# A change to a kernel

A Trainium2 kernel in raw Bass. Each change is traced through the code before it is run; then its result is given, and at the end why.

## The inputs

From the reference program:

~~~python
D_MODEL = 1024
BATCH = 1
SEQ = 256
DEPTH = 2
N_MIXERS = 4
HEAD_DIM = 64
N_HEADS = D_MODEL // HEAD_DIM
ROT_DIM = HEAD_DIM // 4
ROPE_THETA = 500000.0
Q_BLOCK = 128
DIL_CONFIGS = ((128, 1), (512, 4), (2048, 16))
N_HEADS_DIL = 8
DIL_GROUP_WIDTH = N_HEADS_DIL * HEAD_DIM
DIL_IN_WIDTH = len(DIL_CONFIGS) * 3 * DIL_GROUP_WIDTH
IDX_HEADS = 8
IDX_DIM = 64
TOPK_TOKENS = 256
DSA_IN_WIDTH = 3 * D_MODEL + IDX_HEADS * IDX_DIM + IDX_DIM + IDX_HEADS
MOBA_BLOCK = 256
MOBA_TOPK = 3
MOBA_Q_CHUNK = 32
D_FF = 4 * D_MODEL
PLE_DIM = 256
EPS = 1e-6
GRID_W = 64
CTX_LEN = 256
ROPE_THETA_2 = 10000.0
N_MOD = 6
MLA_HEADS = 8
MLA_NOPE = 64
MLA_ROPE = 32
MLA_V = 64
MLA_Q_RANK = 384
MLA_KV_RANK = 256
POOL_WINDOWS = (2, 4, 8, 16)
POOL_WIDTH = 512
POOL_GROUP = POOL_WIDTH // len(POOL_WINDOWS)
MIX0_IN = MLA_Q_RANK + MLA_KV_RANK + MLA_ROPE + POOL_WIDTH
MIX0_OUT = MLA_HEADS * MLA_V + POOL_WIDTH
GQA_HEADS = 8
GQA_KV_HEADS = 2
GQA_HEAD_DIM = 128
D_FF_2 = 2816
CONV_W = 3
def setup_inputs(seed=0):
    out = dict(first_inputs(seed))
    for name, value in second_inputs(seed + 1).items():
        if name != "x":
            out[name + "_2"] = value
    return out
def setup_inputs(seed=0):
    import zlib
    import numpy as np
    out = dict(_drawn_inputs(seed))
    spreads = {}
    factors = {'g_ple': 7.303,
     'ctx_2': 2.94,
     'b_mod_2': 2.848,
     'mla_g_q_2': 8.0,
     'mla_g_kv_2': 8.0,
     'pool_scale_2': 6.97,
     'gqa_g_q_2': 8.0,
     'gqa_g_k_2': 8.0,
     'ffn_conv_b_2': 8.0}
    for name, (base, spread) in spreads.items():
        noise = np.random.default_rng([zlib.crc32(name.encode()), seed]).standard_normal(out[name].shape)
        drawn = base * np.exp(spread * noise) if base else spread * noise
        out[name] = __import__('jax').numpy.asarray(drawn.astype(out[name].dtype))
    for name, factor in factors.items():
        out[name] = (out[name] * factor).astype(out[name].dtype)
    return out
~~~

## The kernel

This version passes the check below. Parts that the changes do not touch are left out, as marked.

~~~python
from contextlib import ExitStack
import concourse.bass as bass
import numpy as np
from concourse import mybir
F32 = mybir.dt.float32
F32R = mybir.dt.float32r
I32 = mybir.dt.int32
ALU = mybir.AluOpType
ACT = mybir.ActivationFunctionType
AX = mybir.AxisListType
P = 128
D = 1024
S = 256
T2 = 2 * S
KD = D // P
# ... lines 16 to 19 left out
HEADS, HD = 16, 64
# ... lines 21 to 27 left out
SLOT = 2048
RAW = 3
SPLIT = 3
# ... lines 31 to 78 left out
class Counting:
    def __init__(self, noted):
        self.noted, self.seen, self.count, self.engine, self.sems = noted, {}, {}, {}, {}
        self.last = {}
    def raised(self, engine, family, key=None, by=1):
# ... lines 84 to 86 left out
        self.last[engine] = (family, self.count[family])
        return by
    def note(self, family, key):
        self.seen[family, key] = self.count[family]
    def end(self, engine, i):
        self.seen["end", (engine, i)] = self.last.get(engine)
    def after(self, family, key=None):
        return self.noted[family, key] if self.noted else 1
    def after_phase(self, engine, i):
        last = self.noted["end", (engine, i)] if self.noted else None
        return (self.sems[last[0]], last[1]) if last else None
# ... lines 98 to 104 stand in the diff
        for f in FAMILIES:
            C.sems[f] = ctx.enter_context(nc.semaphore(f))
        landed = [ctx.enter_context(nc.semaphore(f"landed{i}")) for i in range(RAW)]
        loaded = {n: ctx.enter_context(nc.semaphore(f"loaded_{n}")) for n in ("squares", "rows", "freq", "pos", "x", "arena", "p")}
# ... lines 109 to 115 left out
        whi = sb("whi", [P, SPLIT, SLOT], F32R)
        wlo = sb("wlo", [P, SPLIT, SLOT], F32R)
        h = sb("h", [P, KD, T2])
        uh = sb("uh", [P, KD, T2], F32R)
        ul = sb("ul", [P, KD, T2], F32R)
# ... lines 121 to 137 left out
        ps = ctx.enter_context(nc.psum_tensor("ps", [P, 8, 512], F32))
        def arena(name, shape, off, dt=F32):
            n = int(np.prod(shape[1:])) * 4
            assert off + n <= 65536, (name, off + n)
            return nc.alloc_sbuf_tensor_at(name, shape, dt, offset=HH0 + off)
        K = 1024
        rows = arena("rows", [P, 4, P], 0)
        xin = arena("xin", [P, 4, D], 4 * K)
# ... lines 146 to 167 left out
        qm = arena("qm", [P, 8, T2], 0)
        km = arena("km", [P, 8, T2], 16 * K)
        vm = arena("vm", [P, 4, 512], 32 * K)
        kr = arena("kr", [P, T2], 62 * K)
        ropem = arena("ropem", [P, 2, S], 40 * K)
        ch = arena("ch", [P, 5, T2], 42 * K, F32R)
        cl = arena("cl", [P, 5, T2], 52 * K, F32R)
        qg = arena("qg", [P, 8, S], 0)
# ... lines 176 to 184 stand in the diff
        cacc = arena("cacc", [P, 2, 512], 24 * K)
        csil = arena("csil", [P, 2, 512], 28 * K)
        def hid(buf, t, T):
            return buf[:, t * T:(t + 1) * T]
        chunks = []
        phases = []
        def linear(name, W, nk, cols, T, kind, mode="T", m=P, xin=("u", 0), kmax=8, tok0=0, k0=0, split=True, last=None):
            job = dict(kind="linear", name=name, evac=kind, T=T, mode=mode, m=m, x=xin, tok0=tok0, groups=[])
            for g, (c0, nc_) in enumerate(cols):
                grp = []
                nparts = -(-nk // kmax)
                sizes = [nk // nparts + (1 if i < nk % nparts else 0) for i in range(nparts)]
                a = 0
                for kn in sizes:
                    ck = dict(job=job, g=g, k=a, kn=kn, C=nc_, src=W[(k0 + a) * P:(k0 + a + kn) * P, c0:c0 + nc_],
                              r=len(chunks), first=a == 0, last=a + kn == nk)
                    assert kn * nc_ <= SLOT
                    chunks.append(ck)
                    grp.append(ck)
                    a += kn
                job["groups"].append(grp)
            phases.append(job)
            return job
        def phase(kind, **kw):
            phases.append(dict(kind=kind, **kw))
        def pairs(c0, n, w=256):
            return [(c0 + j, w) for j in range(0, n, w)]
        phase("init")
        for l in range(2):
# ... lines 214 to 222 left out
            else:
                Wi = A["w_in_dil"][0]
                for g in range(3):
                    linear(f"dil_qk{g}", Wi, 8, pairs(g * 1536, 1024), S, "qk2")
                    linear(f"dil_v{g}", Wi, 8, pairs(g * 1536 + 1024, 512), S, "v", mode="V")
                phase("softmax", what="dil")
                linear("dil_out", A["w_out_dil"][0], 4, pairs(0, D), S, "y")
            phases[-1].update(stat="y")
            phase("join", T=S, stat="h", gain=("g_mix_post", l))
            phase("apply", src="h", n=8, T=S, gain=("g_ffn_pre", l))
            linear(f"ff_in{l}", A["w_ff_in"][l], 8, pairs(0, DFF), S, "relu2")
            linear(f"ff_out{l}", A["w_ff_out"][l], 32, pairs(0, D), S, "y", xin=("h", 0))
# ... lines 235 to 242 stand in the diff
            if l == 0:
                phase("stats", src="h", n=8, T=T2, D=D)
            phase("apply", src="h", n=8, T=T2, mod=(l, 0))
            if l == 0:
                Wi = A["mix0_w_in_2"][0]
                linear("mix_p", Wi, 8, pairs(672, 512), T2, "mixp")
                linear("mix_c", Wi, 8, [(0, 256), (256, 256), (512, 160)], T2, "mixc")
# ... lines 250 to 312 left out
        splits = [c for c in chunks if "s" in c]
        for p in phases:
            before = phases[p["i"] - 1] if p["i"] else None
            p["barrier"] = True
# ... lines 317 to 329 stand in the diff
                p["barrier"] = False
            elif p["name"] == "uk":
                p["fed"] = lambda k, b=before["i"] - 1: (b, 3 + k)
                p["barrier"] = False
            elif p["name"] == "uv":
                p["barrier"] = False
            elif before["kind"] == "linear" and before["evac"] == "relu2":
                p["fed"] = lambda k, b=before["i"]: (b, k // 2)
                p["barrier"] = False
            elif before["kind"] == "linear" and before["evac"] == "conv":
                p["fed"] = lambda k, b=before["i"]: (b, k // 2 * 2 + 1, k % 2)
                p["barrier"] = False
            elif before["kind"] == "linear" and p["x"][0] == "u" and not before.get("stat"):
                p["barrier"] = False
        gi = 0
        for p in phases:
            if p["kind"] == "linear":
                for g in p["groups"]:
# ... lines 348 to 354 stand in the diff
                for g in p["groups"]:
                    group_sem[g[0]["gi"]] = "group_read_v" if p["evac"] in VREADS else "group_read_s"
        def late_splits(p):
# ... lines 358 to 364 stand in the diff
            while i >= 0 and phases[i]["kind"] != "linear":
                i -= 1
            return late_splits(phases[i])[1] if i >= 0 else []
        def tokens(p):
            return slice(p.get("tok0", 0), p.get("tok0", 0) + p["T"])
# ... lines 370 to 387 left out
        def operand(p, k, T, hi):
            name, off = p["x"]
            t = tokens(p)
            if name == "u":
# ... lines 392 to 400 stand in the diff
        def segs(T):
            return [(s, slice(s * S, (s + 1) * S)) for s in range(T // S)]
        def softmax_units(what):
            units = []
            if what == "dil":
                for pair in range(4):
                    for q in range(2):
                        for hd in (2 * pair, 2 * pair + 1):
# ... lines 409 to 415 left out
                            units.append(dict(prod=prod, W=3 * nk * P, mask=(0 if q == 0 else 384), vals=vals,
                                              scale=HD ** -0.5, rows=(o, o + 64), pair=pair, q=q, opair=pair, col=q * P))
# ... lines 418 to 458 left out
        def at(family, key=None):
            return C.sems[family], C.after(family, key)
        def ended(i):
            return [v for v in (C.after_phase(e, i - 1) for e in ENGINES) if v] if i and phases[i]["barrier"] else []
# ... lines 463 to 465 left out
        def _(sp):
            with nc.allow_non_contiguous_dma(reason="small"):
# ... lines 468 to 478 left out
                for l in range(2):
                    sp.dma_start(rows[0:66, 1 + l, :], A["ffn_conv_w_2"][l].rearrange("j (k p) -> (j k) p", p=P)).then_inc(loaded["rows"], 16)
                    sp.dma_start(rows[66:88, 1 + l, :], A["ffn_conv_b_2"][l:l + 1].rearrange("a (k p) -> (a k) p", p=P)).then_inc(loaded["rows"], 16)
                sp.dma_start(rows[0:96, 3, :], row(A["b_mod_2"])).then_inc(loaded["rows"], 16)
                for c in chunks:
                    r = c["r"]
                    if r >= RAW:
                        o = chunks[r - RAW]
                        if "s" in o:
                            sp.wait_ge(*at("weights_low", o["s"]))
                        else:
                            sp.wait_ge(*at("weights_used", ("mod", o["r"])))
                    dst = raw[:, r % RAW, 0:c["kn"] * c["C"]].rearrange("p (k c) -> p k c", k=c["kn"])
                    sp.dma_start(dst, c["src"].rearrange("(k p) c -> p k c", p=P)).then_inc(landed[r % RAW], 16)
                sp.wait_ge(*at("turned_copied", (phases[-1]["i"], 7)))
                for t in range(2):
                    sp.dma_start(out[0].rearrange("(t p) d -> p t d", p=P)[:, t, :], xin[:, t, :]).then_inc(stored, 16)
                sp.wait_ge(stored, 32)
        n_arena = [0]
        for p in phases:
            if p.get("name") == "dil_qk0":
                p["loads"] = [(masks[:, :], A["const_masks"])]
            if p.get("name") == "gqa_q":
# ... lines 502 to 509 stand in the diff
        @block.tensor
        def _(pe):
            def up(family, key=None):
                return C.sems[family], C.raised("tensor", family, key)
            def mm(out_, lhsT, rhs, start, stop):
                return pe.matmul(out_, lhsT, rhs, start=start, stop=stop, skip_group_check=True)
# ... lines 516 to 523 left out
            def swap_pending():
                while pending:
                    q, g = pending.pop()
                    tile, perm, _, _, r = rotation(q, g)
                    pe.wait_ge(*at("group_read_s", ("group", q["groups"][g][0]["gi"])))
                    if swaps[0] >= 2:
                        pe.wait_ge(*at("rotated", swaps[0] - 2))
                    if q["evac"] in ("qg", "kg"):
# ... lines 532 to 534 left out
                        else:
                            pe.wait_ge(*at("rotated", swaps[0] - 1))
                            mm(ps[:, 6, :], ones, sq[:, 0, :], True, True)
                            last = mm(ps[:, 7, :], ones, sq[:, 1, :], True, True)
                        last.then_inc(*up("stat_summed", ("head", swaps[0])))
                    mm(ps[0:r, 4 + swaps[0] % 2, :].rearrange("p (t c) -> p t c", t=2)[:, 0:tile.shape[1], :], perm, tile, True, True).then_inc(
                        *up("swapped", swaps[0]))
                    swaps[0] += 1
            swaps = [0]
            def linear_pe(p):
# ... lines 545 to 551 stand in the diff
                        A_ = acc(c, T)
                        if p["mode"] == "T":
                            tiles = [(j, j * p["m"], p["m"]) for j in range(c["C"] // p["m"])]
                            if c["C"] == 160:
                                tiles = [(0, 0, P), (1, 64, 96)]
                            if p["evac"] == "poolw":
# ... lines 558 to 561 left out
                            for (j, c0, m), k in steps:
                                kk = c["k"] + k
                                if g == 0 and j == 0 and p["fed"]:
                                    pe.wait_ge(*at("operand_low", p["fed"](kk)))
# ... lines 566 to 572 left out
                        else:
                            nt = T // P
                            for t in range(nt):
                                b, col = (t, 0) if nt == 2 else (t // 2, (t % 2) * 256)
                                o = ps[:, (c["gi"] % 2) * 2 + b, col:col + 256]
                                for k in range(c["kn"]):
                                    kk = c["k"] + k
                                    if g == 0 and t == 0 and p["fed"]:
                                        pe.wait_ge(*at("operand_low", p["fed"](kk)))
                                    w = [b_[:, s, k * 256:(k + 1) * 256] for b_ in (whi, wlo)]
                                    x = [operand(p, kk, T, hi)[:, t * P:(t + 1) * P] for hi in (True, False)]
                                    mm(o, x[0], w[0], k == 0, False)
                                    mm(o, x[0], w[1], False, False)
                                    last = mm(o, x[1], w[0], False, k == c["kn"] - 1)
                                if t == 0:
                                    swap_pending()
                        last.then_inc(*up("weights_used", c["s"]))
                    if g - 1 in p["mods"]:
# ... lines 591 to 597 stand in the diff
                                last = pe.transpose(ps[:, 5, k * S + t * P:k * S + (t + 1) * P], pin[:, t, k * P:(k + 1) * P], ident)
                        last.then_inc(*up("turned", (p["i"], "p")))
                    swap_pending()
                    if rotation(p, g):
                        pending.append((p, g))
# ... lines 603 to 608 stand in the diff
                if c["gi"] >= 2:
                    pe.wait_ge(*at(group_sem[c["gi"] - 2], ("group", c["gi"] - 2)))
                pe.wait_ge(*at(group_sem[c["gi"] - 1], ("group", c["gi"] - 1)))
                s = c["s"] % SPLIT
                pe.wait_ge(*at("operand_low", (p["i"] - 4, "pool")))
                for g in range(4):
                    w = [b[:, s, g * P:(g + 1) * P] for b in (whi, wlo)]
# ... lines 616 to 619 left out
                last.then_inc(*up("weights_used", c["s"]))
            def mod_products(n, pair):
                first, after = mod_batch(n)
                r0 = MOD_ROWS - 2 - 2 * (n - first)
                if n == first and n > 0:
                    pe.wait_ge(*at("mod_rows", n - 1))
                for half, c in enumerate(pair):
# ... lines 627 to 630 left out
                    last.then_inc(*up("weights_used", ("mod", c["r"])))
            def mod_turn(n):
                if not batch_ends(n):
                    return
                pe.wait_ge(*at("mod_rows", n))
                for j in range(4):
                    last = mm(ps[:, 6, MOD_ROWS * j:MOD_ROWS * (j + 1)], modrow[:, j * P:(j + 1) * P], select, True, True)
                last.then_inc(*up("mod_turned", n))
            for p in phases:
# ... lines 640 to 647 stand in the diff
                    for k in range(8):
                        if k >= 3:
                            pe.wait_ge(*at("turned_copied", ("x", k - 3)))
                        for t in range(4):
                            last = pe.transpose(ps[:, 1 + k % 3, t * P:(t + 1) * P], xin[:, t, k * P:(k + 1) * P], ident)
# ... lines 653 to 660 left out
                elif kind == "stats":
                    for k in range(p["n"]):
                        pe.wait_ge(*at("stat_squares", (i, k)))
                        mm(ps[:, 4, 0:p["T"]], ones, sq[:, k % 2, 0:p["T"]], k == 0, k == p["n"] - 1).then_inc(
                            *up("stat_summed", (i, k)))
                elif kind == "join":
                    for g in range(4):
                        square_sums(p, g)
# ... lines 669 to 674 stand in the diff
                    def z(hd):
                        o = (hd % 2) * 64
                        if hd >= 4:
                            pe.wait_ge(*at("stick_weights", (i, hd - 4)))
                        b = hd % 4
                        qh = q1[o:o + 64, hd // 2, :]
                        mm(ps[:, b, 0:256], k1[o:o + 64, hd // 2, 0:P], qh, True, False)
                        mm(ps[:, b, 256:384], k1[o:o + 64, hd // 2, P:S], qh[:, P:S], False, True).then_inc(
                            *up("scores", (i, hd)))
                    def attend(hd):
                        b = hd % 2
                        pe.wait_ge(*at("masked", (i, hd)))
                        pair, o = hd // 2, (hd % 2) * 64
                        if pair >= 2 and hd % 2 == 0:
                            pe.wait_ge(*at("operand_low", (i, pair - 2)))
                        dst = ps[o:o + 64, 4 + pair % 2, 0:S]
                        vv = [v1[:, t, hd * 64:(hd + 1) * 64] for t in range(2)]
                        mm(dst[:, 0:256], vv[0], sba[:, b, 0:256], True, False)
                        mm(dst[:, 128:256], vv[1], sba[:, b, 256:384], False, True).then_inc(
# ... lines 694 to 696 left out
                    for hd in range(HEADS):
# ... lines 698 to 700 left out
                        pe.wait_ge(*at("fail_ready", (i, hd)))
# ... lines 702 to 713 left out
                elif kind == "softmax":
                    units = softmax_units(p["what"])
                    def scores(u):
# ... lines 717 to 721 left out
                        for lhsT, rhs, col in u["prod"]:
                            width = rhs.shape[-1]
                            c0 = 0
# ... lines 725 to 780 left out
        def _(act):
            def up(family, key=None):
                return C.sems[family], C.raised("scalar", family, key)
            def own():
                return C.sems[C.last["scalar"][0]], C.last["scalar"][1]
# ... lines 786 to 802 left out
            def angles_and_conditioning():
# ... lines 804 to 810 left out
                nc.scalar.activation(silu[:, 0, :], vec[:, ROW["c_2"]:ROW["c_2"] + 8], ACT.Exp, scale=-1.0).then_inc(
                    *up("scalar_step"))
                act.wait_ge(*own())
                nc.scalar.activation(silu[:, 1, :], vec[:, ROW["c_ctx_2"]:ROW["c_ctx_2"] + 8], ACT.Exp, scale=-1.0).then_inc(
# ... lines 815 to 817 left out
            def head_rstd_pending():
                while pending:
                    q, g = pending.pop()
                    n = heads[0]
                    src, dst = ((ps[:, 6 + n % 2, :], y[:, n % 2, :]) if q["evac"] == "qg" else (ps[:, 6:8, :], y[:, 2:4, :]))
                    act.wait_ge(*at("stat_summed", ("head", n)))
                    act.wait_ge(*own())
                    nc.scalar.activation(dst, src, ACT.Ln, scale=1.0 / P, bias=small[:, 40:41]).then_inc(*up("scalar_step"))
                    act.wait_ge(*own())
                    nc.scalar.activation(dst, dst, ACT.Exp, scale=-0.5).then_inc(*up("rstd_ready", ("head", n)))
                    heads[0] += 1
            def hidden_high_conv(p, g):
                for j in range(2):
                    act.wait_ge(*at("group_read_v", (p["i"], g, j)))
                    act.wait_ge(*own())
                    nc.scalar.activation(hid(hh, g - 1 + j, p["T"]), csil[:, j, 0:p["T"]], ACT.Copy).then_inc(
                        *up("operand_high", (p["i"], g, j)))
# ... lines 835 to 841 stand in the diff
                if T == S:
                    if g >= 2:
                        act.wait_ge(*at("squares_folded" if p["kind"] == "linear" else "stat_summed", (i, g - 2)))
# ... lines 845 to 847 left out
                else:
                    if g >= 1:
                        act.wait_ge(*at("squares_folded", (i, g - 1)))
# ... lines 851 to 853 left out
            def rstd_of(p):
                act.wait_ge(*at("stat_summed", (p["i"], 3)))
                act.wait_ge(*own())
                nc.scalar.activation(lnv[:, 0:p["T"]], ps[:, 4, 0:p["T"]], ACT.Ln, scale=1.0 / D, bias=small[:, 40:41]).then_inc(
                    *up("scalar_step"))
                act.wait_ge(*own())
                nc.scalar.activation(rstd[:, 0:p["T"]], lnv[:, 0:p["T"]], ACT.Exp, scale=-0.5).then_inc(
                    *up("rstd_ready", p["i"]))
            def evac(p, grp):
                c = grp[0]
# ... lines 864 to 869 stand in the diff
                    act.wait_ge(*own())
                    nc.scalar.activation(dst, A_, ACT.Copy, scale=HD ** -0.5 if g < 4 else 1.0).then_inc(
                        *up("group_read_s", key))
                elif kind == "qk2":
                    grp_no = int(p["name"][-1])
                    act.wait_ge(*own())
                    nc.scalar.activation(qk2[:, grp_no * 8 + g * 2:grp_no * 8 + g * 2 + 2, :], A_, ACT.Copy).then_inc(
                        *up("group_read_s", key))
                elif kind == "v":
# ... lines 879 to 883 left out
                    if name == "stick_v":
                        dst = v1[:, :, g * 256:(g + 1) * 256]
                    elif name.startswith("dil_v"):
                        c0 = int(name[-1]) * 512 + g * 256
                        dst = v2[:, :, c0:c0 + 256]
                    elif name == "uv":
                        dst = vm[:, :, g * 256:(g + 1) * 256].rearrange("p (b t) c -> p b t c", b=2)
                    else:
                        dst = vg[:, :, :].rearrange("p (b t) c -> p b t c", b=2)
                    act.wait_ge(*own())
                    nc.scalar.activation(dst, src, ACT.Copy).then_inc(*up("group_read_s", key))
                elif kind == "relu2":
                    act.wait_ge(*own())
                    nc.scalar.activation(work[:, c["gi"] % 2, :, 0:S], A_, ACT.Relu).then_inc(*up("group_read_s", key))
                    if g >= 1:
                        hidden_high(p, g - 1)
# ... lines 900 to 909 stand in the diff
                        nc.scalar.activation(y[:, 2 * g:2 * g + 2, :], A_, ACT.Copy).then_inc(*up("group_read_s", key))
                    else:
                        act.wait_ge(*own())
                        nc.scalar.activation(y[:, 4, :], A_[:, 0, :], ACT.Copy).then_inc(*up("scalar_step"))
                        act.wait_ge(*own())
                        nc.scalar.activation(kr[0:96, :], A_[0:96, 1, :], ACT.Copy).then_inc(*up("group_read_s", key))
                elif kind == "mixp":
                    for j in range(2):
                        act.wait_ge(*own())
                        nc.scalar.activation(pbuf[:, 2 * g + j, :, PAD:PAD + S], A_[:, j, :].rearrange("p (s c) -> p s c", s=2), ACT.Copy).then_inc(
                            *up("group_read_s", key if j else None))
                elif kind == "uq":
                    act.wait_ge(*own())
                    nc.scalar.activation(qm[0:96, 2 * g:2 * g + 2, :], A_[0:96], ACT.Copy).then_inc(*up("group_read_s", key))
                elif kind == "uk":
                    for par in range(2):
                        act.wait_ge(*own())
                        nc.scalar.activation(km[0:64, 4 * g + par:4 * g + 4:2, :], A_[64 * par:64 * par + 64], ACT.Copy).then_inc(
                            *up("group_read_s", key if par else None))
                elif kind in ("qg", "kg"):
                    n = heads[0] + len(pending)
                    dst, gain_, sq_ = ((qg[:, 2 * g:2 * g + 2, :], "gqa_g_q", sq[:, g % 2, :].rearrange("p (t c) -> p t c", t=2)) if kind == "qg"
# ... lines 932 to 935 left out
                    nc.scalar.activation(sq_, A_, ACT.Square).then_inc(*up("stat_squares", ("head", n)))
# ... lines 937 to 962 left out
            def mod_rows(n, pair):
# ... lines 964 to 969 left out
            for p in phases:
# ... lines 971 to 1011 left out
                elif kind == "apply":
                    for k in range(p["n"]):
                        act.wait_ge(*at("normed", (i, k)))
                        dst = ch if p.get("dst") == "c" else uh
# ... lines 1016 to 1023 left out
                        nc.scalar.activation(dst[:, k_, 0:p["T"]], y[:, p.get("s0", 0) + k, 0:p["T"]], ACT.Copy).then_inc(
# ... lines 1025 to 1028 left out
                elif kind == "linear":
                    for grp in p["groups"]:
# ... lines 1031 to 1041 left out
                        if p["evac"] in ("qg", "kg"):
                            pending.append((p, grp[0]["g"]))
                        elif rotation(p, grp[0]["g"]):
                            heads[0] += 1
                        if grp[0]["g"] in p["mods"]:
                            mod_rows(*p["mods"][grp[0]["g"]])
                        if not already and grp[-1]["s"] + SPLIT not in early + late:
# ... lines 1049 to 1055 stand in the diff
                                *up("operand_high", (i, "p")))
                    if p.get("stat"):
                        squares_of(p, 3)
                        for s in early:
# ... lines 1060 to 1065 left out
                elif kind == "stick":
                    def ex(hd):
# ... lines 1068 to 1072 left out
                        nc.scalar.activation(sbe[:, b, :], sbt[:, b, :], ACT.Exp, scale=-1.0).then_inc(*up("scalar_step"))
                        if hd >= 2:
                            act.wait_ge(*at("fail_ready", (i, hd - 2)))
                        act.wait_ge(*own())
                        nc.scalar.activation(sbl[:, b, :], sbe[:, b, :], ACT.Ln, bias=1.0).then_inc(
                            *up("weights_exp", (i, hd)))
                    def high(pair):
                        act.wait_ge(*at("attended", (i, 2 * pair + 1)))
                        act.wait_ge(*own())
                        nc.scalar.activation(uh[:, pair, 0:S], ps[:, 4 + pair % 2, 0:S], ACT.Copy).then_inc(
# ... lines 1083 to 1171 left out
        def _(dve):
            def up(family, key=None):
                return C.sems[family], C.raised("vector", family, key)
            def own():
                return C.sems[C.last["vector"][0]], C.last["vector"][1]
# ... lines 1177 to 1199 left out
            def evac(p, grp):
                c = grp[0]
                T, kind, i, g = p["T"], p["evac"], p["i"], c["g"]
                key = ("group", c["gi"])
                A_ = acc(c, T)
                if kind == "y":
                    dve.wait_ge(*at("weights_used", grp[-1]["s"]))
                    dve.wait_ge(*own())
                    nc.vector.tensor_copy(y[:, 2 * g:2 * g + 2, 0:T], A_).then_inc(*up("group_read_v", key))
                elif kind == "relu2":
                    dve.wait_ge(*at("group_read_s", key))
                    w = work[:, c["gi"] % 2, :, 0:S]
                    yy = y[:, 2 * (g % 2):2 * (g % 2) + 2, 0:S]
                    dve.wait_ge(*own())
                    nc.vector.tensor_tensor(yy, w, w, ALU.mult).then_inc(*up("normed", (i, g)))
                    if g >= 1:
                        hidden_low(p, g - 1)
# ... lines 1217 to 1233 stand in the diff
                elif kind in ("gated", "gated2"):
                    dve.wait_ge(*at("weights_used", grp[-1]["s"]))
                    src = A_
                    if kind == "gated2":
                        src = y[:, 2 * g:2 * g + 2, 0:T]
                        dve.wait_ge(*own())
                        nc.vector.tensor_tensor(src, A_, src, ALU.add).then_inc(*up("vector_step"))
                    l, which = p["mod"]
                    for j in range(2):
                        for s_, sl in segs(T):
                            k = 2 * g + j
                            dve.wait_ge(*own())
                            nc.vector.scalar_tensor_tensor(h[:, k, sl], src[:, j, sl], mod_at(l, which, k, s_), h[:, k, sl], ALU.mult, ALU.add).then_inc(
                                *up("group_read_v", key))
                elif kind == "poolw":
                    for t in range(4):
# ... lines 1250 to 1252 left out
                        nc.vector.scalar_tensor_tensor(ul[:, 4 + t, :], ps[:, t, :], sc, uh[:, 4 + t, :].bitcast(F32), ALU.mult, ALU.subtract).then_inc(
# ... lines 1254 to 1284 left out
                nc.vector.tensor_scalar(silu[:, :, :], silu[:, :, :], 1.0, None, ALU.add).then_inc(*up("vector_step"))
# ... lines 1286 to 1307 left out
                    nc.vector.tensor_tensor(tile, tile, wide(cos), ALU.mult).then_inc(*up("vector_step"))
# ... lines 1309 to 1311 left out
                        t, rs = ((tile, y[:, swaps[0] % 2, :].rearrange("p (t c) -> p t c", t=2)) if q["evac"] == "qg"
                                 else (kg[:, :, :], y[:, 2:4, :]))
# ... lines 1314 to 1337 left out
                        nc.vector.tensor_tensor(a, a, rcount[:, g, :], ALU.mult).then_inc(*up("vector_step"))
# ... lines 1339 to 1348 left out
                    nc.vector.tensor_tensor(total, total, pair[0], ALU.add).then_inc(*up("vector_step"))
# ... lines 1350 to 1352 left out
            def mod_keep(n):
                if not batch_ends(n):
                    return
                first, after = mod_batch(n)
                l, c0, c1 = first // 12, first % 12, (after - 1) % 12 + 1
                sums = ps[:, 6, 0:4 * MOD_ROWS].rearrange("p (j c s) -> p c j s", j=4, s=2)
                dst = modc[:, l, 4 * c0:4 * c1, :].rearrange("p (c j) s -> p c j s", j=4)
# ... lines 1360 to 1363 left out
                    nc.vector.tensor_tensor(dst[:, :, :, s_], sums[:, 0:c1 - c0, :, s_], base, ALU.add).then_inc(*up("mod_kept", n))
# ... lines 1365 to 1368 left out
                        nc.vector.tensor_scalar(scales, scales, 1.0, None, ALU.add).then_inc(*up("mod_kept", n))
            for p in phases:
# ... lines 1371 to 1383 left out
                    nc.vector.tensor_copy(ang[:, :], posi[:, :]).then_inc(*up("vector_step"))
                    dve.wait_ge(*own())
                    nc.vector.tensor_scalar(ang[:, :], ang[:, :], freq[:, 0:1], None, ALU.mult).then_inc(*up("vector_step"))
# ... lines 1387 to 1411 left out
                        nc.vector.tensor_scalar(t, t, -3.1415925, None, ALU.max).then_inc(*up("normed", "angles"))
# ... lines 1413 to 1433 left out
                            nc.vector.tensor_tensor(d, src[:, k, 0:T], rstd[:, 0:T], ALU.mult).then_inc(*up("normed", (i, k)))
# ... lines 1435 to 1441 left out
                elif kind == "join":
                    for g in range(4):
                        for k in (2 * g, 2 * g + 1):
                            dve.wait_ge(*own())
                            nc.vector.scalar_tensor_tensor(y[:, k, 0:S], y[:, k, 0:S], gain(p, k), rstd[:, 0:S], ALU.mult, ALU.mult).then_inc(
# ... lines 1447 to 1449 left out
                        nc.vector.tensor_tensor(hh_, hh_, y[:, 2 * g:2 * g + 2, 0:S], ALU.add).then_inc(
                            *up("tiles_ready", (i, g)))
                elif kind == "linear":
                    for grp in p["groups"]:
# ... lines 1454 to 1459 left out
                        if p.get("stat") and g >= 1:
# ... lines 1461 to 1463 left out
                        if grp[-1]["s"] + SPLIT not in early + late:
                            split_low(grp[-1]["s"] + SPLIT)
                        if p["evac"] == "mixc" and g == 0:
# ... lines 1467 to 1473 stand in the diff
                                *up("operand_low", (i, "p")))
                        if p["evac"] == "uq":
                            part = kr[64:96, :].rearrange("p (o c) -> p o c", o=1).to_broadcast([32, 2, T2])
                            dve.wait_ge(*own())
                            nc.vector.tensor_copy(km[64:96, 2 * g:2 * g + 2, :], part).then_inc(*up("vector_step"))
# ... lines 1479 to 1485 left out
                elif kind == "stick":
                    def fail(hd):
                        b = hd % 2
                        dve.wait_ge(*at("weights_exp", (i, hd)))
                        if hd >= 2:
                            dve.wait_ge(*at("fail_summed", (i, hd - 2)))
                        dve.wait_ge(*own())
                        nc.vector.scalar_tensor_tensor(sbf[:, b, :], ps[:, hd % 4, 0:384], 0.0, sbl[:, b, :], ALU.max, ALU.add).then_inc(
# ... lines 1494 to 1496 left out
                        nc.vector.tensor_tensor(f, f, past2, ALU.mult).then_inc(*up("fail_ready", (i, hd)))
# ... lines 1498 to 1502 left out
                        nc.vector.scalar_tensor_tensor(a, a, 1.0, past2, ALU.min, ALU.mult).then_inc(*up("masked", (i, hd)))
# ... lines 1504 to 1540 left out
                        nc.vector.tensor_reduce(small[:, 4 + b:5 + b], src, AX.X, ALU.max).then_inc(*up("vector_step"))
                        dve.wait_ge(*own())
                        nc.vector.tensor_scalar(small[:, b:b + 1], small[:, 4 + b:5 + b], -u["scale"], None, ALU.mult).then_inc(
                            *up("max_ready", (i, n)))
# ... lines 1545 to 1600 left out
def kernel(**inputs):
# ... lines 1602 to 1606 left out
    def program(noted):
        nc = bacc.Bacc("TRN2", target_bir_lowering=False, num_devices=1, dynamic_dma_scratch_size=1024)
        A = {n: nc.dram_tensor("in_" + n, a.shape, mybir.dt.from_np(a.dtype), kind="ExternalInput").ap()
# ... lines 1610 to 1616 left out
~~~

## The check

Each version is built for the chip and then run in the instruction-level simulator with its race detector on. The run must end, and the outputs must be finite and agree with the reference within bounds. A version can fail by a data race, a semaphore race, a deadlock, NaN or inf, wrong values, a read of memory that it has not written, or a refusal by the build. The simulator fills memory that was never written with NaN and refuses most reads of bytes that still belong to an earlier tile.

## Change 1, to the kernel above

~~~diff
--- before.py
+++ after.py
@@ -98,7 +98,7 @@
 FAMILIES = """weights_high weights_low weights_used scalar_step vector_step
  group_read_s group_read_v operand_high operand_low stat_squares stat_summed rstd_ready
  normed moved rotated swapped scores weights_exp weights_normed turned turned_copied attended
- max_ready fail_ready fail_summed stick_weights masked mod_rows mod_turned mod_kept gated_silu tiles_ready squares_folded""".split()
+ ple_done max_ready fail_ready fail_summed stick_weights masked mod_rows mod_turned mod_kept gated_silu tiles_ready squares_folded""".split()
 def build(nc, A, out, noted, dry_stop=None):
     C = Counting(noted)
     with ExitStack() as ctx:
@@ -176,9 +176,8 @@
         kg = arena("kg", [P, 2, T2], 8 * K)
         vg = arena("vg", [P, 4, S], 12 * K)
         ropeg = arena("ropeg", [P, 2, S], 16 * K)
-        pin = arena("pin", [P, 2, S], 0)
-        ph_ = arena("ph", [P, 2, S], 2 * K, F32R)
-        pl_ = arena("pl", [P, 2, S], 4 * K, F32R)
+        pin, ph_, pl_ = y[:, 0:2, S:T2], uh[:, 0:2, S:T2], ul[:, 0:2, S:T2]
+        pp = arena("pp", [P, KD, S], 16 * K)
         ge = arena("ge", [P, 2, 2, S], 8 * K)
         work = sb("work", [P, 2, 2, S])
         modrow = lnv[:, :]
@@ -235,8 +234,8 @@
             phases[-1].update(stat="y")
             phase("join", T=S, stat="h", gain=("g_ffn_post", l))
             phase("apply", src="h", n=8, T=S, gain=("g_ple", l))
+            linear(f"ple{l}", A["w_ple"][l], 2, [(0, D)], S, "ple", xin=("u", 0), tok0=S)
             linear(f"gate{l}", A["w_ple_gate"][l], 8, pairs(0, D), S, "gate")
-            linear(f"ple{l}", A["w_ple"][l], 2, pairs(0, D), S, "addgated", xin=("p", 0))
             phases[-1].update(stat="h")
         for l in range(2):
             Tt = T2 if l == 0 else S
@@ -317,13 +316,16 @@
             if p["kind"] != "linear":
                 continue
             p["fed"] = None
-            if before["kind"] == "apply" and before.get("dst") != "c":
+            if before["kind"] == "apply" and before.get("dst") != "c" and p["evac"] != "ple":
                 p["fed"] = lambda k, b=before["i"]: (b, k)
                 p["barrier"] = False
             elif p["name"] == "pool_w":
                 p["barrier"] = False
-            elif p["evac"] == "addgated":
-                p["fed"] = lambda k, b=before["i"]: (b, "p")
+            elif p["evac"] == "ple":
+                p["fed"] = lambda k, b=p["i"] - 3: (b, "p")
+                p["barrier"] = False
+            elif p["evac"] == "gate":
+                p["fed"] = lambda k, b=p["i"] - 2: (b, k)
                 p["barrier"] = False
             elif p["name"] == "uq":
                 p["fed"] = lambda k, b=before["i"]: (b, k)
@@ -348,7 +350,7 @@
                     for c in g:
                         c["gi"] = gi
                     gi += 1
-        VREADS = {"y", "gated", "gated2", "addgated", "conv", "poolw"}
+        VREADS = {"y", "gated", "gated2", "conv", "poolw"}
         group_sem = {}
         for p in phases:
             if p["kind"] == "linear":
@@ -358,7 +360,7 @@
             if p["kind"] != "linear" or phases[p["i"] + 1]["kind"] in ("linear", "final", "dump") or phases[p["i"] + 1]["mods"]:
                 return [], []
             s = p["groups"][-1][-1]["s"]
-            return ([s + 1], [s + 2, s + SPLIT]) if p["name"] == "dil_out" or p["evac"] == "addgated" else ([], [s + SPLIT])
+            return ([s + 1], [s + 2, s + SPLIT]) if p["name"] == "dil_out" else ([], [s + SPLIT])
         def waiting_splits(i):
             if phases[i]["kind"] == "linear" or i + 1 >= len(phases) or phases[i + 1]["kind"] != "linear":
                 return []
@@ -392,9 +394,7 @@
                 return (uh if hi else ul)[:, off + k, t]
             if name == "h":
                 return hid(hh if hi else hl, off + k, T)
-            if name == "c":
-                return (ch if hi else cl)[:, off + k, t]
-            return (ph_ if hi else pl_)[:, k, :]
+            return (ch if hi else cl)[:, off + k, t]
         def acc(g, T, cols=None):
             b = (g["gi"] % 2) * 2
             return ps[:, b:b + 2, 0:T]
@@ -502,8 +502,8 @@
                 p["loads"] = [(ropeg[:, :, :], A["const_rope2"][:, 2 * S:].rearrange("p (j c) -> p j c", j=2))]
             if p.get("name") == "mix_p":
                 p["loads"] = [(rcount[:, :, :], A["const_rcount"].rearrange("p (g c) -> p g c", g=4))] + [(ropem[:, :, :], A["const_rope2"][:, 0:2 * S].rearrange("p (j c) -> p j c", j=2))]
-            if p.get("name", "").startswith("gate"):
-                p["loads"] = [(pin[:, :, :], A["p"][int(p["name"][4:]), 0].rearrange("(t p) d -> p t d", p=P))]
+            if p.get("name", "").startswith("ff_in"):
+                p["loads"] = [(pin[:, :, :], A["p"][int(p["name"][5:]), 0].rearrange("(t p) d -> p t d", p=P))]
             for _ in p.get("loads", ()):
                 n_arena[0] += 1
             p["arena_value"] = 16 * n_arena[0]
@@ -545,7 +545,9 @@
                 T = p["T"]
                 for g, grp in enumerate(p["groups"]):
                     for c in grp:
-                        if c["first"] and c["gi"] >= 2:
+                        if p["evac"] == "gate" and c["first"] and g < 2:
+                            pe.wait_ge(*at("moved", ("ple", p["i"] - 1, (c["gi"] % 2) * 2 + 1)))
+                        elif c["first"] and c["gi"] >= 2:
                             pe.wait_ge(*at(group_sem[c["gi"] - 2], ("group", c["gi"] - 2)))
                         pe.wait_ge(*at("weights_low", c["s"]))
                         s = c["s"] % SPLIT
@@ -591,7 +593,7 @@
                         mod_turn(p["mods"][g - 1][0])
                     if g in p["mods"]:
                         mod_products(*p["mods"][g])
-                    if p["name"].startswith("gate") and g == 1:
+                    if p["name"].startswith("ff_out") and g == 1:
                         pe.wait_ge(loaded["arena"], p["arena_value"])
                         for k in range(2):
                             for t in range(2):
@@ -603,6 +605,24 @@
                 if p.get("stat"):
                     pe.wait_ge(*at("squares_folded", (p["i"], 3)))
                     mm(ps[:, 4, 0:T], ones, rstd[:, 0:T], True, True).then_inc(*up("stat_summed", (p["i"], 3)))
+            def ple_pe(p):
+                c = p["groups"][0][0]
+                pe.wait_ge(*at("weights_low", c["s"]))
+                for before in (2, 1):
+                    pe.wait_ge(*at(group_sem[c["gi"] - before], ("group", c["gi"] - before)))
+                pe.wait_ge(*at("operand_low", p["fed"](0)))
+                s = c["s"] % SPLIT
+                for g in range(4):
+                    for j in range(2):
+                        o = ps[:, g, j * S:(j + 1) * S]
+                        for k in range(2):
+                            c0 = k * D + (2 * g + j) * P
+                            w = [b[:, s, c0:c0 + P] for b in (whi, wlo)]
+                            x = [operand(p, k, S, hi) for hi in (True, False)]
+                            mm(o, w[0], x[0], k == 0, False)
+                            mm(o, w[0], x[1], False, False)
+                            last = mm(o, w[1], x[0], False, k == 1)
+                    last.then_inc(*(up("ple_done", (p["i"], g)) if g < 3 else up("weights_used", c["s"])))
             def pool_pe(p):
                 c = p["groups"][0][0]
                 pe.wait_ge(*at("weights_low", c["s"]))
@@ -640,8 +660,9 @@
                 kind, i = p["kind"], p["i"]
                 if kind != "linear":
                     swap_pending()
-                for sem, value in ended(i):
-                    pe.wait_ge(sem, value)
+                if kind != "apply":
+                    for sem, value in ended(i):
+                        pe.wait_ge(sem, value)
                 if kind == "init":
                     pe.wait_ge(loaded["squares"], 16)
                     pe.wait_ge(loaded["x"], 32)
@@ -669,6 +690,8 @@
                 elif kind == "linear":
                     if p["evac"] == "poolw":
                         pool_pe(p)
+                    elif p["evac"] == "ple":
+                        ple_pe(p)
                     else:
                         linear_pe(p)
                 elif kind == "stick":
@@ -835,7 +858,7 @@
             def squares_of(p, g):
                 T, i = p["T"], p["i"]
                 src = y if p["stat"] == "y" else h
-                if p["kind"] == "linear" and p["evac"] != "addgated":
+                if p["kind"] == "linear" and p["evac"] != "gate":
                     act.wait_ge(*at("group_read_v", ("group", p["groups"][g][0]["gi"])))
                 else:
                     act.wait_ge(*at("tiles_ready", (i, g)))
@@ -864,6 +887,13 @@
                 T, kind, i, g = p["T"], p["evac"], p["i"], c["g"]
                 key = ("group", c["gi"])
                 A_ = acc(c, T)
+                if kind == "ple":
+                    for q in range(4):
+                        act.wait_ge(*(at("ple_done", (i, q)) if q < 3 else at("weights_used", c["s"])))
+                        act.wait_ge(*own())
+                        nc.scalar.activation(pp[:, 2 * q:2 * q + 2, :], ps[:, q, :].rearrange("p (t c) -> p t c", t=2), ACT.Copy).then_inc(
+                            *up("moved", ("ple", i, q)))
+                    return
                 act.wait_ge(*at("weights_used", grp[-1]["s"]))
                 if kind == "qk1":
                     dst = (q1 if g < 4 else k1)[:, (g % 4) * 2:(g % 4) * 2 + 2, :]
@@ -900,10 +930,13 @@
                     if g == len(p["groups"]) - 1:
                         hidden_high(p, g)
                 elif kind == "gate":
-                    if g >= 2:
-                        act.wait_ge(*at("normed", ("gate", i, g - 2)))
-                    act.wait_ge(*own())
-                    nc.scalar.activation(ge[:, g % 2, :, :], A_, ACT.Exp, scale=-1.0).then_inc(*up("group_read_s", key))
+                    e = ge[:, g % 2, :, :]
+                    act.wait_ge(*own())
+                    nc.scalar.activation(e, A_, ACT.Exp, scale=-1.0).then_inc(*up("group_read_s", key))
+                    act.wait_ge(*own())
+                    nc.scalar.activation(e, e, ACT.Ln, bias=1.0).then_inc(*up("scalar_step"))
+                    act.wait_ge(*own())
+                    nc.scalar.activation(y[:, 2 * g:2 * g + 2, 0:S], e, ACT.Exp, scale=-1.0).then_inc(*up("moved", ("gate", i, g)))
                 elif kind == "mixc":
                     if g < 2:
                         act.wait_ge(*own())
@@ -1049,7 +1082,7 @@
                             split_high(grp[-1]["s"] + SPLIT)
                         if p["name"] == "stick_qk" and grp[0]["g"] == 0:
                             angles_and_conditioning()
-                        if p["name"].startswith("gate") and grp[0]["g"] == 2:
+                        if p["name"].startswith("ff_out") and grp[0]["g"] == 2:
                             act.wait_ge(*at("turned", (i, "p")))
                             act.wait_ge(*own())
                             nc.scalar.activation(ph_[:, :, :], ps[:, 5, :].rearrange("p (k c) -> p k c", k=2), ACT.Copy).then_inc(
@@ -1217,17 +1250,10 @@
                     if g == len(p["groups"]) - 1:
                         hidden_low(p, g)
                 elif kind == "gate":
-                    dve.wait_ge(*at("group_read_s", key))
-                    gg = ge[:, g % 2, :, :]
-                    dve.wait_ge(*own())
-                    nc.vector.tensor_scalar(gg, gg, 1.0, None, ALU.add).then_inc(*up("vector_step"))
-                    dve.wait_ge(*own())
-                    nc.vector.reciprocal(y[:, 2 * g:2 * g + 2, 0:S], gg).then_inc(*up("normed", ("gate", i, g)))
-                elif kind == "addgated":
-                    dve.wait_ge(*at("weights_used", grp[-1]["s"]))
+                    dve.wait_ge(*at("moved", ("gate", i, g)))
                     yy = y[:, 2 * g:2 * g + 2, 0:S]
                     dve.wait_ge(*own())
-                    nc.vector.tensor_tensor(yy, A_, yy, ALU.mult).then_inc(*up("group_read_v", key))
+                    nc.vector.tensor_tensor(yy, pp[:, 2 * g:2 * g + 2, :], yy, ALU.mult).then_inc(*up("vector_step"))
                     hh_ = h[:, 2 * g:2 * g + 2, 0:S]
                     dve.wait_ge(*own())
                     nc.vector.tensor_tensor(hh_, hh_, yy, ALU.add).then_inc(*up("tiles_ready", (i, g)))
@@ -1467,7 +1493,7 @@
                             pool_windows(p)
                         if p["name"] == "stick_qk" and g == 0:
                             conditioning()
-                        if p["name"].startswith("gate") and g == 2:
+                        if p["name"].startswith("ff_out") and g == 2:
                             dve.wait_ge(*at("operand_high", (i, "p")))
                             dve.wait_ge(*own())
                             nc.vector.tensor_tensor(pl_[:, :, :], ps[:, 5, :].rearrange("p (k c) -> p k c", k=2), ph_[:, :, :].bitcast(F32), ALU.subtract).then_inc(
~~~

### Trace

1. The hunks in order.
   - `FAMILIES` gains `ple_done`: one more semaphore.
   - `pin, ph_, pl_` become views of columns 256 to 511 of `y`, `uh` and `ul`, tiles 0 and 1. `pp` is new, at arena 16K.
   - `ple{l}` moves before `gate{l}`, as one chunk `[(0, D)]` with `tok0=S`. `stat="h"` now lands on `gate`.
   - `fed` and `barrier` are set for `ple` and `gate`. `VREADS`, `late_splits` and `operand` lose the old case.
   - The load of `p` moves to `ff_in`.
   - PE: `gate` groups 0 and 1 wait on `moved`, the transposes move to `ff_out` g 1, `ple_pe` is new, and `apply` skips `ended`.
   - ScalarE: `squares_of` condition, `ple` evacuation, `gate` as Exp, Ln, Exp, and the high split in `ff_out` g 2.
   - VectorE: `gate` multiplies by `pp` and adds to `h`; the low split is in `ff_out` g 2.

2. Chunk shape. nk=2 and kmax=8 give one part of kn=2, C=1024. `kn * nc_` = 2048 meets `assert kn * nc_ <= SLOT`. In `ple_pe`, c0 = k*1024 + (2g+j)*128. First trip 0, middle (k=1, g=1, j=1) 1408, last 1024+896 = 1920, ending at 2048. This matches the `(k c)` layout of `raw`. `operand` gives `uh[:, k, 256:512]`, which is what `ph_` names, and `ul` likewise.

3. PSUM accumulation. Each output is `ps[:, g, j*256:(j+1)*256]`, half of a bank. For j=0 six matmuls run, the first with start. Then j=1 starts in the same bank. Does that start destroy j=0? The Trainium skill's PSUM page says such a start clears the bits of the bank, not data. The j=0 group has finished, so its data stays. Closed.

4. Who orders the `ple` writes to banks 0 to 3? With ff_out groups at gi G-4..G-1, `ple` has gi=G and waits for `group_sem` of G-2 and G-1, both `group_read_v` of kind `y`. Those cover both bank pairs. `join` uses bank 4. `fed(0)` is `(p["i"] - 3, "p")`; the phases are ff_out, join, apply, ple, so i-3 is ff_out, where VectorE raises `operand_low` `(i, "p")`. The key exists.

5. Evacuation and reuse. ScalarE waits `ple_done` for q 0 to 2 and `weights_used` for q 3, so it reads bank q while PE writes q+1 or later. `gate` g 0 and 1 have gi G+1 and G+2, on both bank pairs. Each waits for `moved` q = (gi%2)*2+1, i.e. 1 or 3. ScalarE issues q in order with `own()` waits, so q=1 covers bank 0. For g=2 the wait is on gi G+1, `group_read_s`, raised by the first Exp. Is `("group", G)`, never raised, waited on? Only gi G+2 would ask for it as gi-2, and the new branch replaces that wait. Closed.

6. The input p. The load adds one to `n_arena` at `ff_in`; `ff_out` carries the same total, so the PE wait covers it. The issuing lines are left out. At T=S the printed `relu2`, `y` and `join` code touches only `y[..., 0:S]`, so `pin` is disjoint. Transposes at g 1 write bank 5; four 128-column pieces fill 512. ScalarE waits for `turned` and writes `ph_`. VectorE waits for `operand_high` and then reads bank 5, so the two readers do not meet there. `apply` writes `uh[:, k, 0:256]` and does not reach the views.

7. Could the move into `ff_out` deadlock? PE reaches the transposes after g 1's chunks. ScalarE waits for `turned` at g 2, and VectorE for `operand_high` at g 2. PE before `turned` needs only the splits of g 1 and the load. VectorE's square fold of g 1 needs ScalarE's squares of g 1, which need only VectorE's own group read. No cycle shows in the printed lines.

8. Arena. `pp` takes 8*256*4 = 8192 bytes, 16K to 24K; `ge` is 8K to 12K. Both lie on `hh`. PE reads of `hh` in ff_out precede `ple_done`; the TensorE page states that matmuls complete in program order. VectorE's reads of `hh` preceded the `operand_low` that PE awaited. Closed. `pp` is read by VectorE after `moved` ("gate", i, g), which ScalarE raises after all four `ple` copies through its `own()` chain. So its bytes are written.

9. The `y` overwrite. ScalarE now writes `y[:, 2g:2g+2, 0:S]` in `gate`. VectorE's apply may still read `y` for the low part. PE waits for `operand_low` `(apply, k)` for every k at g 0, j 0, through `fed` b = i-2. ScalarE waits for `weights_used` of that group. So g 0 already implies all eight reads are over. The removed wait `normed ("gate", i, g - 2)` protected `ge` from VectorE, which no longer reads `ge`; ScalarE reuses it behind `own()`. Closed.

10. Splits. Let ff_out end at s=L. Its late split is L+3; L+1 is `ple` and L+2 is `gate` g 0. `ple` precedes a linear phase, so `late_splits` is empty and it splits L+4 after its `weights_used`. `gate` g 0 then splits L+5, and the default late entry covers the last. Each slot is refilled once, with no gap. The old triple for `addgated` only deferred splits.

11. PE skipping `ended` at `apply`. A following linear phase waits `operand_low` of the apply for k=0 before its first matmul, except `ple` (step 4). `pool_pe` waits gi-1 and gi-2, which covers banks 0 to 3, plus its own operand. Bank 4 still read by `rstd_of`: `ple` does not write it, and a swap into bank 4 in a linear phase that the apply feeds comes after that apply's low parts, hence after the read. Closed.

12. Statistics. `squares_of` in `gate` waits for `tiles_ready`, raised by VectorE after adding into `h`. VectorE g waits for `moved` g; ScalarE's squares of g-1 need tiles g-1. No cycle either way round. `gate` now carries `stat="h"`, so PE sums in bank 4 at its end.

13. Values. exp(-ln(1+exp(-z))) is the sigmoid. With `g_ple` scaled by 7.303, |z| of tens would leave exp finite, and the relative error grows about as |z| times fp32 rounding. If exp reached inf, the old reciprocal path had the same inf. In fp32 the product with `pp` equals the old product. The ScalarE page notes the Exp table is not fp32-exact. Three chained lookups stay small beside wrong-value bounds, though those bounds are not shown.

14. Hidden places: the engine that raises `moved` elsewhere, the assignment of `mods` to groups, the bank of `mod_products`, and the loader's wait. A mod batch given to `ple` would lack its PE products, and a second engine on `moved` might be refused. None of the printed lines shows either.

15. Weighing. No fault was found. The riskiest new access is ScalarE's write of `y[:, 2g:2g+2, 0:S]` in `gate`, closed by `pe.wait_ge(*at("operand_low", p["fed"](kk)))` together with ScalarE's `weights_used` wait. Next is the reuse of `ple` banks, closed by the wait on `moved`. The forecast is a pass, with the remaining doubt in the omitted mod and loader lines.

Verdict before the run: it passes the check (chance of passing: 75 in 100).

### Result

The version passed the check.

## Why change 1 passed

A near version failed with a data race:

~~~text
PsumBankConflict: PSUM bank conflict (core 0): PE WRITE(ps) and the earlier Activation READ(ps) both use PSUM bank 2, partitions 0-31, and nothing orders them: the earlier instruction is Activation instruction #249 and engine PE is only synchronized with Activation instructions through #248.
Prior Instruction I-13170 : ACT Activation wait:S[moved]>=2 out=[dt.float32@pp_84_set+1024:[[2048, 128], [1, 512]]] in=[dt.float32@ps_set+1024:[[4096, 128], [1, 512]], 0, 1, 0] func=ActivationFunctionType.Copy  update:S[moved]++1
[cut]
~~~

From that version to this one:

~~~diff
--- before.py
+++ after.py
@@ -547,5 +547,5 @@
                     for c in grp:
                         if p["evac"] == "gate" and c["first"] and g < 2:
-                            pe.wait_ge(*at("moved", ("ple", p["i"] - 1, 2 * g + 1)))
+                            pe.wait_ge(*at("moved", ("ple", p["i"] - 1, (c["gi"] % 2) * 2 + 1)))
                         elif c["first"] and c["gi"] >= 2:
                             pe.wait_ge(*at(group_sem[c["gi"] - 2], ("group", c["gi"] - 2)))
~~~

The tightest place is `gate`'s first write into banks that ScalarE is still copying into `pp`. `acc` places a group in banks `(g["gi"] % 2) * 2` and the next one, while `ple_pe` fills banks 0 to 3 and ScalarE empties bank q at `moved` q, in order.

This version waits for q = `(c["gi"] % 2) * 2 + 1`. An even `gi` takes banks 0 and 1 and waits for q=1. An odd `gi` takes banks 2 and 3 and waits for q=3. ScalarE's `own()` waits make q=3 cover q=2.

The near version used `2 * g + 1`, so g=0 waited only for q=1. Its message names the ScalarE read `ps_set+1024`: 1024 fp32 at 512 per bank is bank 2, and `pp_84_set+1024` is tile 4, so this is the q=2 copy, instruction #249. PE was synchronized only through #248, which is q=1. PE nevertheless wrote bank 2, so that group had an odd `gi`; it is likely `gate` g=0, since the message does not print the PE instruction.

The deciding rule is in both the message and the Trainium skill's PSUM page: two engines on one bank and quadrant must be ordered. The bank formula is in the code. This version has not been run on a chip.

The trace in hindsight. The forecast was right. Step 5 decided it: it quoted the wait as `(gi%2)*2+1` and tied it to ScalarE's ordered copies. It wrote out bank 0 only and left the parity of `gi` unformed; the formula holds for both parities, and the near message shows an odd one.

No conclusion is false, but the word "only" in step 7 is: before `turned`, PE also waits at g 1 for `group_sem` of gi-2 and, where `mods` assigns products, for `landed` and, at a batch's end or start, for `mod_rows`. Step 14 names left-out mod and loader lines and guesses that a second engine on `moved` "might be refused"; the build and the simulator accepted the version. Step 6 rests on unseen loading lines, and step 11's swap order partly on unseen reads. The pass settles these for the checker and these inputs only, along with the accuracy doubt in step 13.

To carry over. When a new phase fills PSUM banks 0 to 3 and the next phase reuses them in pairs chosen by a running group number, derive the awaited copy from that same parity, not from the group's index inside its phase, and check both parities.
